# A change to a kernel

A Trainium2 kernel in raw Bass. Each change is traced through the code before it is run; then its result is given, and at the end why.

## The inputs

From the reference program:

~~~python
D_MODEL = 1024
BATCH = 1
SEQ = 256
DEPTH = 2
N_A = DEPTH // 2
N_B = DEPTH - N_A
M_HEADS = 4
M_DQK = 128
M_DV = D_MODEL // M_HEADS
M_CHUNK = 64
M_SPLITS = [M_HEADS * M_DQK, 2 * M_HEADS * M_DQK, 2 * M_HEADS * M_DQK + M_HEADS * M_DV,
            2 * M_HEADS * M_DQK + 2 * M_HEADS * M_DV, 2 * M_HEADS * M_DQK + 2 * M_HEADS * M_DV + M_HEADS]
M_IN = 2 * M_HEADS * M_DQK + 2 * M_HEADS * M_DV + 2 * M_HEADS
A_HEADS = 8
A_DH = D_MODEL // A_HEADS
ROT_DIM = A_DH // 4
ROPE_THETA = 500000.0
MOBA_BLOCK = 256
MOBA_TOPK = 3
Q_BLOCK = 128
D_FF = 2816
CONV_W = 3
EPS = 1e-6
D_CONV = 512
CONV_WIDTH = 31
N_HEADS = 8
D_HEAD_OUT = 64
D_ATTN = N_HEADS * D_HEAD_OUT
D_MIX = D_CONV + D_ATTN
Q_LORA = 256
KV_LORA = 128
N_IDX_HEADS = 8
D_IDX = 64
TOPK_MAX = 256
N_BUCKETS = 32
MAX_DISTANCE = 128
SPLIT_SIZES = (D_CONV, D_CONV, D_CONV, Q_LORA, KV_LORA, D_IDX, N_IDX_HEADS, D_ATTN)
D_IN_PROJ = sum(SPLIT_SIZES)
_drawn_inputs = setup_inputs
def setup_inputs(seed=0):
    out = dict(first_inputs(seed))
    for name, value in second_inputs(seed + 1).items():
        if name != "x":
            out[name + "_2"] = value
    return out
def setup_inputs(seed=0):
    import zlib
    import numpy as np
    out = dict(_drawn_inputs(seed))
    spreads = {}
    factors = {'kv_norm': 3.752,
     'k_norm': 4.663,
     'b_norm': 5.331,
     'b_q_norm': 4.8,
     'f_conv_b': 2.697,
     'conv_b_2': 3.037,
     'conv_ln_b_2': 4.277,
     'conv_ln_g_2': 2.87,
     'q_norm_g_2': 3.891,
     'kv_norm_g_2': 4.371,
     'g_post_2': 2.717}
    for name, (base, spread) in spreads.items():
        noise = np.random.default_rng([zlib.crc32(name.encode()), seed]).standard_normal(out[name].shape)
        drawn = base * np.exp(spread * noise) if base else spread * noise
        out[name] = __import__('jax').numpy.asarray(drawn.astype(out[name].dtype))
    for name, factor in factors.items():
        out[name] = (out[name] * factor).astype(out[name].dtype)
    return out
~~~

## The kernel

This version passes the check below. Parts that the changes do not touch are left out, as marked.

~~~python
from contextlib import ExitStack
import numpy as np
import concourse.bass as bass
from concourse import mybir
F32 = mybir.dt.float32
ALU = mybir.AluOpType
ACT = mybir.ActivationFunctionType
AX = mybir.AxisListType
P = 128
T = 256
TB = T // P
D = 1024
DC = D // P
EPS = 1e-6
M_HEADS, M_DQK, M_DV = 4, 128, 256
# ... lines 16 to 24 left out
KV_LORA = 128
TOPK = 64
IDX_ORDER = ((0, 2), (1, 3), (4, 6), (5, 7), (0, 2, 4, 6), (1, 3, 5, 7))
BUCKETS, MAX_DISTANCE = 32, 128
# ... lines 29 to 32 left out
DIAG = P + T
# ... lines 34 to 42 left out
NCOL = -(-_n // P) * P
# ... lines 44 to 50 left out
NTURN = NCOL // P
# ... lines 52 to 89 left out
    bucket = np.where(dist < exact, dist, np.minimum(large, BUCKETS - 1))
    put("bucket", (np.arange(BUCKETS)[:, None] == bucket[None, :]).astype(np.float32))
    return c
def model(nc, I, out):
    with ExitStack() as ctx:
# ... lines 95 to 97 left out
        def S(name):
            if name not in sems:
                sems[name] = ctx.enter_context(nc.semaphore(name))
            return sems[name]
        ring = sb("ring", [P, RING, 2048])
        fring = sb("fring", [P, 2, 3, 2048])
        work = sb("work", [P, 6 * 2048])
        hT = sb("hT", [P, DC, T])
        xg = sb("xg", [P, DC, T])
        sq = sb("sq", [P, DC, T])
        consts = sb("consts", [P, NCONST])
        cols = sb("cols", [P, NCOL])
        ones = sb("ones", [P, T])
        ms = sb("ms", [P, 2 * T])
        lny = sb("lny", [P, 2 * T])
        nwt = sb("nwt", [P, 2 * T])
        rstd = sb("rstd", [P, 2 * T])
        rcol = sb("rcol", [P, TB])
        sml = sb("sml", [P, 192])
        mod = sb("mod", [P, DEPTH, 24])
        cact = sb("cact", [P, 8])
        pb = [ctx.enter_context(nc.psum_tensor(f"bank{i}", [P, 512], F32)) for i in range(8)]
        def W(a, b):
            return work[:, a:b]
        def pc(name, w, at=0):
            a = CONST[name][0] + at
            return consts[:, a:a + w]
        def col(name, i):
            return cols[:, bass.ds(COLS[name][0] + i, 1)]
        def three(ap, n):
            return ap.rearrange("p (a b) -> p a b", a=n)
        ident = pc("ident", P)
        rbc = rstd[:, 0:T]
        rbc2 = rbc.unsqueeze(1).broadcast_to([P, 2, T])
        m_q, m_k = three(W(0, 1024), 4), three(W(1024, 2048), 4)
# ... lines 133 to 143 stand in the diff
        gain_row = nc.dram_tensor("gain_row", (1, D), F32)
        skewed = nc.dram_tensor("bias_skewed", (8, P * (3 * P + 1)), F32)
        pstage = three(W(0, NCOL), NTURN)
# ... lines 147 to 167 left out
        def spaced(at, step):
            return three(W(at, at + 2 * step), 2)[:, :, 0:P]
# ... lines 170 to 231 left out
        def slot8(n):
            return slot(n).rearrange("p (k n) -> p k n", k=8)
# ... lines 234 to 259 left out
        ring_count, before = [], []
# ... lines 261 to 265 left out
        def arrived(eng, n):
            eng.wait_ge(S(f"ring{place(n)}"), ring_count[n])
        def product(eng, n):
            eng.wait_ge(S("product"), n + 1)
# ... lines 270 to 289 left out
        def _(sp):
            def load(n):
                if before[n] is not None:
                    product(sp, before[n])
                for dst, src in loads[n]:
                    sp.dma_start(dst, src).then_inc(S(f"ring{place(n)}"), 16)
            def load_up(f, i, par, first=False):
                up = I["f_w_up"][f].rearrange("(k p) n -> p k n", p=P)
                if not first:
                    sp.wait_ge(S("up_done"), FF_STEPS * f + i - 1)
                for j, c in enumerate((i * 256, D_FF + i * 256)):
                    sp.dma_start(fring[:, par, j, :].rearrange("p (k n) -> p k n", k=8),
                                 up[:, :, bass.ds(c, 256)]).then_inc(S(f"f_up{par}"), 16)
# ... lines 303 to 324 left out
            sp.dma_start(ident, I["consts"][:, 0:P]).then_inc(S("ident_in"), 16)
            sp.dma_start(a_norm_rows, I["a_norm"].rearrange("l (c p) -> (l c) p", p=P)).then_inc(S("a_in"), 16)
            first_w = cut(I["a_w_in"][0], 0)
            for m, sem in enumerate(("first_w", "x_in1", "x_in2", "ring0")):
                sp.dma_start(slot8(0)[:, 2 * m:2 * m + 2, :], first_w[:, 2 * m:2 * m + 2, :]).then_inc(S(sem), 16)
            for n in range(1, RING):
# ... lines 331 to 340 stand in the diff
            sp.dma_start(bass.AP(skewed, 0, [[row, P], [P * row, 8], [1, 3 * P]]),
                         bass.AP(scratch, 0, [[0, P], [3 * P, 8], [1, 3 * P]])).then_inc(S("bias_skewed"), 16)
            ffn_loads(0)
            sp.wait_ge(S("up_done"), FF_STEPS)
# ... lines 345 to 352 left out
            sp.wait_ge(S("up_done"), 2 * FF_STEPS)
# ... lines 354 to 385 left out
        def _(act):
            done = [0]
            def link(ins):
                done[0] = done[0] + 1
                ins.then_inc(S("act_step"), 1)
                return done[0]
            def after(n):
                act.wait_ge(S("act_step"), n)
# ... lines 394 to 408 left out
            def root(nn, sums_done, logs_done, bank, size, at=0):
                act.wait_ge(S("ss_done"), sums_done)
                if nn >= 1:
                    act.wait_ge(S("rstd_done"), nn)
                nc.scalar.activation(lny[:, at:at + T], bank, ACT.Ln, scale=1.0 / size, bias=sml[:, 180:181])\
                    .then_inc(S("ln_done"), 1)
                act.wait_ge(S("ln_done"), logs_done)
                guess(nn, lny[:, at:at + T], rstd[:, at:at + T])
# ... lines 417 to 433 left out
            for name, first, r, m in PIECES:
                src = I[name] if name in I else flat[name]
                if name in ("kv_norm", "k_norm"):
                    src = src.rearrange("(c p) -> c p", p=P)
                elif name == "conv_w_2":
                    src = src.rearrange("l j (c p) -> (l j c) p", p=P)
                elif name in I:
                    src = src.rearrange("l (c p) -> (l c) p", p=P)
                elif "conv_w" in name:
                    src = src.rearrange("j c p -> (j c) p")
                act.dma_start(pstage[r % P:r % P + m, r // P, :], src[first:first + m, :])\
                    .then_inc(S("param_in"), 16)
            act.dma_start(consts[:, P:NCONST], I["consts"][:, P:NCONST]).then_inc(S("const_in"), 16)
            act.wait_ge(S("preset"), 3)
            w = I["a_w_in"][0].rearrange("(k p) n -> p k n", p=P)
            act.dma_start(m_gw[:, :, 0:4], w[:, :, 3072:3076]).then_inc(S("gw_in"), 16)
            act.dma_start(m_gw[:, :, 32:36], w[:, :, 3076:3080]).then_inc(S("gw_in"), 16)
            act.dma_start(sml[0:4, 160:161], I["a_b_gates"][0, 0, :].unsqueeze(1)).then_inc(S("gw_in"), 16)
            act.dma_start(sml[32:36, 160:161], I["a_b_gates"][0, 1, :].unsqueeze(1)).then_inc(S("gw_in"), 16)
            act.dma_start(sml[0:BUCKETS, 161:169], I["rel_bias_2"]).then_inc(S("const_in"), 16)
            act.dma_start(sml[:, 64:96], I["k_norm"][0:ROT].partition_broadcast(P)).then_inc(S("gbc_in"), 16)
            act.dma_start(sml[:, 96:128], I["b_q_norm"][0, 0:ROT].partition_broadcast(P)).then_inc(S("gbc_in"), 16)
# ... lines 456 to 483 stand in the diff
            def decay(h):
# ... lines 485 to 521 stand in the diff
                    for v in range(2):
                        for c in range(2):
                            n = 22 * v + 2 * i + c
                            nc.scalar.activation(f_t[v][:, c, :], f_u[:, v, c, 0:T], ACT.Identity,
                                                 bias=col(f"f_conv_b{f}", n),
                                                 scale=col(f"f_conv_w{f}", n)).then_inc(S("tap0_done"), 1)
# ... lines 528 to 764 left out
        def _(pe):
# ... lines 766 to 776 left out
            def token(n, bank, x, x_ready=None):
                arrived(pe, n)
                for b in range(TB):
                    for k in range(DC):
                        if b == 0 and x_ready is not None:
                            x_ready(k)
                        last = mm(bank[:, T * b:T * (b + 1)], x[:, k, P * b:P * (b + 1)], slot8(n)[:, k, :],
                                  start=(k == 0), stop=(k == DC - 1))
                last.then_inc(S("product"), 1)
            def ss(n, bank, src=None):
                pe.wait_ge(S("sum_done"), n)
                mm(bank, ones[:, 0:P], sq[:, 0, :] if src is None else src, start=True, stop=True).then_inc(S("ss_done"), 1)
            def token_rstd(bank):
                for b in range(TB):
                    last = nc.tensor.transpose(bank[:, P * b:P * (b + 1)], rstd[:, P * b:P * (b + 1)], ident)
                last.then_inc(S("rcol_turned"), 1)
# ... lines 793 to 806 left out
            nc.tensor.transpose(pb[7][:, 0:8], a_norm_rows, ident[0:8, 0:8]).then_inc(S("a_norm_turned"), 1)
            turn_x(0)
            pe.wait_ge(S("first_w"), 16)
            for k in range(DC):
# ... lines 811 to 814 left out
                pe.wait_ge(S("xg_ready"), k + 1)
                for c in range(2):
                    last = mm(pb[0][:, T * c:T * (c + 1)], slot8(0)[:, k, P * c:P * (c + 1)], xg[:, k, :],
                              start=(k == 0 and c == 0), stop=(k == DC - 1), skip_group_check=True)
            last.then_inc(S("product"), 1)
# ... lines 820 to 872 stand in the diff
            def m_square_sum(h):
# ... lines 874 to 928 stand in the diff
            for m in range(1, 4):
                feat(12 + m, pb[m], m_y)
# ... lines 931 to 937 left out
            def ffn(f, nth):
                g0 = FF_STEPS * f
                def up_plain(g, par, turn, x_ready, between):
                    pe.wait_ge(S(f"f_up{par}"), 32 * turn)
                    for j in range(2):
                        w = fring[:, par, j, :].rearrange("p (k n) -> p k n", k=8)
                        for c in range(2):
                            for k in range(DC):
# ... lines 946 to 949 left out
                                last = mm(pb[6 + j][:, T * c:T * (c + 1)], w[:, k, P * c:P * (c + 1)],
# ... lines 951 to 957 stand in the diff
                            pe.wait_ge(S("u_ready"), g)
                        if first and c == 0:
                            pe.wait_ge(S("x_s_ready"), f + 1)
                        one, two = pb[4 + 2 * c], pb[5 + 2 * c]
                        for bank, at, w, x in ((one, 0, val[:, 0:4], x_s[:, 0:4, 0:P]),
                                               (one, 1, val[:, 4:8], x_s[:, 4:8, 0:P]),
                                               (one, 2, s_2[par], t_x[1]),
                                               (two, 0, s_1[par], t_x[0]),
                                               (two, 1, gate[:, 0:4], t_x[2]),
# ... lines 967 to 979 stand in the diff
                    w = fring[:, par, 2, :].rearrange("p (k n) -> p k n", k=2)
                    for k in range(2):
                        for m in range(DC):
                            last = mm(pb[m // 2][:, T * (m % 2):T * (m % 2 + 1)], w[:, k, P * m:P * (m + 1)],
                                      f_act[:, par, T * k:T * (k + 1)],
                                      start=(first and k == 0 and m % 2 == 0), stop=(end and k == 1),
                                      skip_group_check=True)
# ... lines 987 to 1322 left out
        def _(dve):
            v = nc.vector
            done = [0, 0]
            def link(ins):
                ins.then_inc(S("dve_step"), 1)
                done[1] += 1
                return done[0] + done[1]
            def after(n):
                dve.wait_ge(S("dve_step"), n)
            def then(ins):
                after(link(ins))
            def mean_square(logs_done, bank, dst, size):
                dve.wait_ge(S("ln_done"), logs_done)
                then(v.tensor_scalar(dst, bank, -0.5 / size, -0.5 * EPS, ALU.mult, ALU.add))
# ... lines 1337 to 1362 left out
            def s_forms(par, turn):
                dve.wait_ge(S(f"f_up{par}"), 32 * turn)
                val, gate = [fring[:, par, j, :].rearrange("p (k n) -> p k n", k=8) for j in range(2)]
                n = link(v.tensor_tensor(s_1[par], gate[:, 0:4], gate[:, 4:8], ALU.add))
                v.tensor_tensor(gate[:, 0:4], val[:, 0:4], gate[:, 0:4], ALU.subtract)
                after(n)
                n = link(v.tensor_tensor(s_2[par], s_1[par], val[:, 0:4], ALU.subtract))
                after(n)
                v.tensor_tensor(s_last[par], val[:, 4:8], s_2[par], ALU.subtract).then_inc(S("s_ready"), 1)
# ... lines 1372 to 1376 left out
            for m in range(4):
                dve.wait_ge(S("x_turned"), m + 1)
# ... lines 1379 to 1406 stand in the diff
            then(v.tensor_tensor_scan(B, ones[0:4, :], lf, 0.0, ALU.mult, ALU.add))
            then(v.tensor_tensor(c, rows[0:4, 0, :], B, ALU.subtract))
# ... lines 1409 to 1451 stand in the diff
            r0, r1 = rows[0:4, 0, :], rows[0:4, 1, :]
            then(v.tensor_copy(r0, pb[6][0:4, 0:T]))
# ... lines 1454 to 1456 left out
            then(v.tensor_tensor(r0, r1, r1, ALU.mult))
            then(v.tensor_tensor(r0, r0, pb[6][0:4, T:2 * T], ALU.mult))
# ... lines 1459 to 1494 stand in the diff
                    v.tensor_reduce(mod[:, l, 4 * m:4 * m + 4],
                                    pb[4 + m % 4][:, :].rearrange("p (c k) -> p c k", c=4), AX.X, ALU.add)\
# ... lines 1497 to 1502 left out
            def raw(l, m):
# ... lines 1504 to 1513 left out
            def ffn(f, nth, nn):
# ... lines 1515 to 1518 left out
                for c in range(DC):
                    ins = v.scalar_tensor_tensor(x_s[:, c, :], hT[:, c, :], col("f_norm", DC * f + c), rbc,
# ... lines 1521 to 1523 left out
                x11, x12, x21, x22 = x_s[:, 0:4, 0:P], x_s[:, 0:4, P:T], x_s[:, 4:8, 0:P], x_s[:, 4:8, P:T]
# ... lines 1525 to 1528 left out
                v.tensor_tensor(t_x[3], x21, t_x[1], ALU.subtract).then_inc(S("t_ready"), 1)
                def plain_out(g):
                    dve.wait_ge(S("up_done"), g + 1)
                    for q in range(2):
                        ins = v.tensor_tensor(f_u[:, q, :, 2:2 + T], three(pb[6 + q][:, :], 2), rbc2, ALU.mult)
                    ins.then_inc(S("u_ready"), 1)
                def products_out(g):
# ... lines 1536 to 1547 stand in the diff
                        then(v.tensor_tensor(f_u43[c], f_u2[c].unsqueeze(1).broadcast_to([P, 2, P]),
                                             three(two[:, 0:2 * P], 2), ALU.add))
                        v.tensor_tensor(spaced(at + P, 516 - P), f_u43[c], three(two[:, 2 * P:4 * P], 2), ALU.add)
                        ins = v.tensor_tensor(f_u[:, 1, c, 2 + P:2 + T], f_u43[c][:, 1, :], two[:, 0:P], ALU.add)
                    ins.then_inc(S("u_ready"), 1)
                def step(g, i, par, ada=None, plain=False, turn=None):
# ... lines 1554 to 1560 left out
                    for tap in (1, 2):
                        marks = [] if tap == 1 else marks
                        new = []
                        for q in (1, 0):
                            for c in range(2):
# ... lines 1566 to 1570 left out
                                ins = v.scalar_tensor_tensor(f_t[q][:, c, :], f_u[:, q, c, tap:tap + T],
# ... lines 1572 to 1635 left out
            v.tensor_copy(rcol[:, 1:2], pb[7][:, P:P + 1]).then_inc(S("rcol_done"), 1)
# ... lines 1637 to 1935 left out
~~~

## The check

Each version is built for the chip and then run in the instruction-level simulator with its race detector on. The run must end, and the outputs must be finite and agree with the reference within bounds. A version can fail by a data race, a semaphore race, a deadlock, NaN or inf, wrong values, a read of memory that it has not written, or a refusal by the build. The simulator fills memory that was never written with NaN and refuses most reads of bytes that still belong to an earlier tile. The race detector takes semaphore waits and drains, with what follows from them, as order. Queue order serves between TensorE's matmuls and transposes, except in the row-tile case below; on another engine it does not order a compute instruction's write after an earlier compute instruction's read, whatever the distance. It also counts as data races, when nothing orders them, two engines on one PSUM bank and 32-partition quadrant, reads included; two matmuls from different row tiles of one tiling mode into one bank and quadrant; and two Pool instructions in which different Q7 cores both read or both write the same 16 partitions, the cores being counted from each operand's start partition. A wait on an engine's compute instruction covers its earlier compute instructions. Most reads of SBUF or PSUM bytes last written under another tensor's name are refused, padding included.

## Change 1, to the kernel above

~~~diff
--- before.py
+++ after.py
@@ -133,11 +133,24 @@
         m_v = three(W(2048, 4096), TB)
         m_o = three(W(4096, 6144), DC)
         m_num = three(W(6144, 8192), DC)
+        m_oc = [W(4096 + 1024 * i, 5120 + 1024 * i).rearrange("p (j c t) -> p j c t", j=2, c=2) for i in range(2)]
         m_gw = W(8192, 8704).rearrange("p (k n) -> p k n", k=DC)
-        m_e = [W(8704 + 384 * i, 9088 + 384 * i) for i in range(2)]
+        m_e = [W(8704, 9088), W(9088, 9472), lny[:, 0:384], nwt[:, 0:384]]
         m_pt = [W(9472 + 384 * i, 9856 + 384 * i) for i in range(2)]
         m_y = three(W(0, 2048), DC)
-        M_O_BANK = (7, 7, 2, 3)
+        M_PAIRS = ((2, 3), (4, 5), (6, 7), (8, 9), (10, 11))
+        K_BANK = ((2, 3), (4, 5))
+        V_BANK = ((6, 4, 5, 0), (6, 2, 3, 7))
+        O_HALF_BANK = ((0, 1), (7, 4))
+        NUM_BANK = (4, 5, 2, 3)
+        SPREAD_BANK = (4, 5)
+        F_BANK = (5, 2)
+        K_RAW, V_RAW, O_RAW = (6144, 7168), 6144, (8192, 9216)
+        fr1 = fring[:, 1, :, :].rearrange("p a b -> p (a b)")
+        m_s1 = [fr1[:, 3072 * i:3072 * i + 1024].rearrange("p (k n) -> p k n", k=4) for i in range(2)]
+        m_s2 = [fr1[:, 3072 * i + 1024:3072 * i + 2048].rearrange("p (k n) -> p k n", k=4) for i in range(2)]
+        m_sl = [fr1[:, 3072 * i + 2048:3072 * i + 3072].rearrange("p (k n) -> p k n", k=4) for i in range(2)]
+        m_t = [fring[:, 0, 2, 512 * i:512 * i + 512].rearrange("p (k n) -> p k n", k=4) for i in range(4)]
         m_sqn = sq[:, 0:4, :]
         rows = W(9856, 11904)[0:36, :].rearrange("p (a t) -> p a t", a=8)
         scratch = nc.dram_tensor("bias_rows", (8, 3 * P), F32)
@@ -331,10 +344,14 @@
                 if n == 4:
                     sp.wait_ge(S("param_in"), 16 * len(PIECES))
                 load(n)
+            load_up(0, 0, 0, True)
+            for n in range(8, 16):
+                load(n)
+            product(sp, 11)
+            load_up(0, 1, 1, True)
             for i in (0, 1):
-                load_up(0, i, i, True)
                 load_down(0, i, i, True)
-            for n in range(8, 20):
+            for n in range(16, 20):
                 load(n)
             sp.wait_ge(S("rows_out"), 16)
             row = 3 * P + 1
@@ -456,28 +473,38 @@
             act.wait_ge(S("x_turned"), 4)
             act.wait_ge(S("h_ready"), 4)
             squares(0)
+            def first_out(u, dst, bank):
+                act.wait_ge(S("three_done"), u + 1)
+                nc.scalar.activation(dst, bank, ACT.Copy).then_inc(S("p1_out"), 1)
+            for c in range(2):
+                first_out(c, W(K_RAW[c] + 512, K_RAW[c] + 640), pb[K_BANK[c][0]][:, 0:P])
             act.wait_ge(S("params_turned"), 2)
-            nc.scalar.activation(cols[:, 0:512], pb[4][:, :], ACT.Copy).then_inc(S("cols_done"), 1)
-            nc.scalar.activation(cols[:, 512:NCOL], pb[5][:, 0:NCOL - 512], ACT.Copy)\
+            nc.scalar.activation(cols[:, 0:512], pb[6][:, :], ACT.Copy).then_inc(S("cols_done"), 1)
+            nc.scalar.activation(cols[:, 512:NCOL], pb[7][:, 0:NCOL - 512], ACT.Copy)\
                 .then_inc(S("cols_done"), 1)
-            root(0, 1, 1, pb[5][:, 0:T], D)
+            root(0, 1, 1, pb[7][:, 0:T], D)
             act.wait_ge(S("rowsT_done"), 1)
-            nc.scalar.activation(work[0:8, 11904:12160], pb[6][0:8, 0:T], ACT.Copy, scale=KV_LORA ** 0.5)\
+            nc.scalar.activation(work[0:8, 11904:12160], pb[3][0:8, 0:T], ACT.Copy, scale=KV_LORA ** 0.5)\
                 .then_inc(S("rows_done"), 1)
             act.wait_ge(S("rows_done"), 1)
             act.wait_ge(S("preset"), 4)
             act.dma_start(scratch.ap(), work[0:8, 11904:12288]).then_inc(S("rows_out"), 16)
+            def v_first_out(p):
+                if p == 1:
+                    act.wait_ge(S("m_raw"), 3)
+                first_out(2 + p, W(V_RAW + 1536, V_RAW + 1792), pb[V_BANK[p][0]][:, T * p:T * (p + 1)])
+            def v_scaled(p):
+                act.wait_ge(S("m_raw"), 3 + p)
+                act.wait_ge(S("rcol_done"), 1)
+                raw = W(V_RAW, V_RAW + 1024).rearrange("p (j b n) -> p j b n", j=2, b=TB)
+                for b in range(TB):
+                    nc.scalar.activation(three(m_v[:, b, 512 * p:512 * p + 512], 2), raw[:, :, b, :],
+                                         ACT.Copy, scale=rcol[:, b:b + 1]).then_inc(S("m_v_out"), 1)
+            v_first_out(0)
             act.wait_ge(S("fabs_done"), 1)
             after(link(nc.scalar.activation(rows[32:36, 2, :], rows[32:36, 1, :], ACT.Exp, scale=-1.0)))
             nc.scalar.activation(rows[32:36, 3, :], rows[32:36, 2, :], ACT.Ln, bias=1.0)\
                 .then_inc(S("fln_done"), 1)
-            for s in range(4):
-                product(act, 4 + s)
-                if s == 0:
-                    act.wait_ge(S("rcol_done"), 1)
-                for b in range(TB):
-                    nc.scalar.activation(m_v[:, b, 256 * s:256 * s + 256], pb[(6 + s) % 8][:, 256 * b:256 * b + 256],
-                                         ACT.Copy, scale=rcol[:, b:b + 1]).then_inc(S("m_v_out"), 1)
             act.wait_ge(S("m_rows_done"), 1)
             nc.scalar.activation(rows[0:4, 3, :], rows[0:4, 2, :], ACT.Exp, scale=-1.0)\
                 .then_inc(S("floor_done"), 1)
@@ -485,37 +512,48 @@
                 act.wait_ge(S("m_tmp"), h + 1)
                 if h == 0:
                     act.wait_ge(S("ccol_done"), 1)
-                e = m_e[h % 2]
+                e = m_e[h]
                 nc.scalar.activation(e[:, 0:T], e[:, 0:T], ACT.Exp, bias=sml[:, h:h + 1])\
                     .then_inc(S("m_exp"), 1)
                 nc.scalar.activation(e[:, T:DIAG], e[:, T:DIAG], ACT.Exp, bias=sml[:, 4 + h:5 + h])\
                     .then_inc(S("m_exp"), 1)
             def numer(h):
                 act.wait_ge(S("m_num_done"), h + 1)
-                bank = pb[h % 2][:, :].rearrange("p (a b) -> p a b", a=2)
+                bank = three(pb[NUM_BANK[h]][:, :], 2)
                 nc.scalar.activation(m_num[:, 2 * h:2 * h + 2, :], bank, ACT.Copy).then_inc(S("m_num_out"), 1)
                 if h >= 2:
                     act.wait_ge(S("m_sqs"), h - 1)
                 nc.scalar.activation(m_sqn[:, 2 * (h % 2):2 * (h % 2) + 2, :], bank, ACT.Square)\
                     .then_inc(S("m_num_out"), 1)
-            decay(0)
-            decay(1)
-            numer(0)
-            decay(2)
-            decay(3)
-            for h in range(1, 4):
+            v_scaled(0)
+            for h in range(4):
+                decay(h)
+            v_first_out(1)
+            v_scaled(1)
+            for h in range(4):
                 numer(h)
+            def o_first_out(u):
+                at = O_RAW[u % 2] + 512
+                first_out(4 + u, W(at, at + P), pb[O_HALF_BANK[u % 2][0]][:, 0:P])
+            def o_sigmoid(u):
+                act.wait_ge(S("m_o_scaled"), u + 1)
+                x = m_oc[u // 2][:, :, u % 2, :]
+                nc.scalar.activation(x, x, ACT.Sigmoid).then_inc(S("m_o_gate"), 1)
+            o_first_out(0)
+            o_first_out(1)
             root_of_ms(1, rows[0:4, 5, :], rows[0:4, 6, :], rows[0:4, 7, :])
             tables(SIGMOID)
-            for h in range(4):
-                act.wait_ge(S("m_o_scaled"), h + 1)
-                nc.scalar.activation(m_o[:, 2 * h:2 * h + 2, :], m_o[:, 2 * h:2 * h + 2, :], ACT.Sigmoid)\
-                    .then_inc(S("m_o_gate"), 1)
+            o_sigmoid(0)
+            o_sigmoid(1)
+            o_first_out(2)
+            o_sigmoid(2)
+            o_first_out(3)
+            o_sigmoid(3)
             def ffn(f):
                 def step(g, i, par, plain=False):
                     if not plain:
                         for c in range(2):
-                            act.wait_ge(S("up_three"), 2 * (g - 1 - f) + c + 1)
+                            act.wait_ge(S("three_done"), 8 + 2 * (g - 1 - f) + c + 1)
                             nc.scalar.activation(f_p1[c], pb[4 + 2 * c][:, 0:P], ACT.Copy).then_inc(S("p1_out"), 1)
                     act.wait_ge(S("u_ready"), g + 1)
                     act.wait_ge(S("act_ready"), g)
@@ -820,53 +858,79 @@
             pe.wait_ge(S("preset"), 2)
             pe.wait_ge(S("h_ready"), 4)
             feat(1, pb[1], xg)
-            feat(2, pb[2], xg)
+            x11, x12, x21, x22 = xg[:, 0:4, 0:P], xg[:, 0:4, P:T], xg[:, 4:8, 0:P], xg[:, 4:8, P:T]
+            def factors(p, i):
+                val, gate = [slot8(n) for n in M_PAIRS[p]]
+                return ((val[:, 0:4], x11), (val[:, 4:8], x21), (m_s2[p % 2], m_t[1]), (m_s1[p % 2], m_t[0]),
+                        (gate[:, 0:4], m_t[2]), (m_sl[p % 2], x22), (gate[:, 4:8], m_t[3]))[i]
+            def by_features(p, c, banks, which):
+                for i in which:
+                    w, x = factors(p, i)
+                    dst = pb[banks[0]][:, P * i:P * i + P] if i < 3 else pb[banks[1]][:, P * (i - 3):P * (i - 2)]
+                    for k in range(4):
+                        last = mm(dst, w[:, k, P * c:P * (c + 1)], x[:, k, :], start=(k == 0), stop=(k == 3))
+                return last
+            def by_tokens(p, i, dst):
+                w, x = factors(p, i)
+                for k in range(4):
+                    last = mm(dst, x[:, k, :], w[:, k, :], start=(k == 0), stop=(k == 3))
+                return last
+            def sums_ready(p):
+                pe.wait_ge(S("s_ready"), p + 1)
+                pe.wait_ge(S("t_ready"), 1)
+            arrived(pe, 2)
+            for c in range(2):
+                by_features(0, c, K_BANK[c], (0, 1))
+            sums_ready(0)
+            for c in range(2):
+                by_features(0, c, K_BANK[c], (2,)).then_inc(S("three_done"), 1)
+                last = by_features(0, c, K_BANK[c], (3, 4, 5, 6))
+                if c == 0:
+                    last.then_inc(S("seven_done"), 1)
+                else:
+                    last.then_inc(S("product"), 2)
             pe.wait_ge(S("param_in"), 16 * len(PIECES))
-            for bank, r0, r1 in ((pb[4], 0, 4), (pb[5], 4, NTURN)):
+            for bank, r0, r1 in ((pb[6], 0, 4), (pb[7], 4, NTURN)):
                 for r in range(r0, r1):
                     last = nc.tensor.transpose(bank[:, P * (r - r0):P * (r - r0 + 1)], pstage[:, r, :], ident)
                 last.then_inc(S("params_turned"), 1)
-            feat(3, pb[3], xg)
             pe.wait_ge(S("cols_done"), 2)
-            ss(1, pb[5][:, 0:T])
-            pe.wait_ge(S("const_in"), 32)
-            mm(pb[6][0:8, 0:3 * P], sml[0:BUCKETS, 161:169], pc("bucket", 3 * P)[0:BUCKETS, :],
-               start=True, stop=True).then_inc(S("rowsT_done"), 1)
             pe.wait_ge(S("gw_in"), 64)
             for k in range(DC):
-                last = mm(pb[4][0:64, 0:T], m_gw[:, k, :], xg[:, k, :], start=(k == 0), stop=(k == DC - 1))
+                o = 64 * (k % 2)
+                last = mm(pb[7][o:o + 64, T:2 * T], m_gw[:, k, :], xg[:, k, :], start=(k < 2), stop=(k >= DC - 2),
+                          skip_group_check=True)
             last.then_inc(S("m_gate_proj"), 1)
+            ss(1, pb[7][:, 0:T])
+            pe.wait_ge(S("const_in"), 32)
+            pe.wait_ge(S("m_raw"), 1)
+            mm(pb[3][0:8, 0:3 * P], sml[0:BUCKETS, 161:169], pc("bucket", 3 * P)[0:BUCKETS, :],
+               start=True, stop=True).then_inc(S("rowsT_done"), 1)
+            half = (slice(0, T), slice(T, 2 * T))
+            arrived(pe, 4)
+            first, second, third, fourth = [pb[i] for i in V_BANK[0]]
+            by_tokens(1, 0, first[:, half[0]])
+            pe.wait_ge(S("m_raw"), 2)
+            by_tokens(1, 1, second[:, half[0]])
+            sums_ready(1)
+            by_tokens(1, 2, second[:, half[1]]).then_inc(S("three_done"), 1)
+            by_tokens(1, 3, third[:, half[0]])
             pe.wait_ge(S("rstd_done"), 1)
-            token_rstd(pb[5])
-            pe.wait_ge(S("rows_done"), 1)
-            token(4, pb[6], xg)
-            token(5, pb[7], xg)
-            pe.wait_ge(S("m_q_out"), 2)
-            token(6, pb[0], xg)
-            token(7, pb[1], xg)
-            pe.wait_ge(S("m_rows_done"), 1)
-            pe.wait_ge(S("rcol_done"), 1)
-            for b in range(TB):
-                last = nc.tensor.transpose(pb[5][:, 4 * b:4 * b + 4], rows[0:4, 5, P * b:P * (b + 1)],
-                                           pc("ident", 4)[0:4, :])
-            last.then_inc(S("ccol_turned"), 1)
+            token_rstd(pb[2])
+            by_tokens(1, 4, third[:, half[1]])
+            pe.wait_ge(S("m_q_out"), 1)
+            by_tokens(1, 5, fourth[:, half[0]])
+            by_tokens(1, 6, fourth[:, half[1]]).then_inc(S("product"), 2)
             head_row = pc("head_row", 4 * P)[0:4, :]
-            def spread(h, row, sem):
-                last = mm(pb[4 + h // 2][:, T * (h % 2):T * (h % 2 + 1)], head_row[:, P * h:P * (h + 1)], row,
+            def spread(h, banks, row, sem):
+                last = mm(pb[banks[h // 2]][:, T * (h % 2):T * (h % 2 + 1)], head_row[:, P * h:P * (h + 1)], row,
                           start=True, stop=True)
                 if h % 2:
                     last.then_inc(S(sem), 1)
-            spread(0, rows[0:4, 6, :], "m_spread")
-            spread(1, rows[0:4, 6, :], "m_spread")
-            pe.wait_ge(S("ccol_done"), 1)
-            spread(2, rows[0:4, 6, :], "m_spread")
-            spread(3, rows[0:4, 6, :], "m_spread")
             def m_scores(h):
-                if h == 0:
-                    pe.wait_ge(S("m_k_out"), 2)
                 if h >= 2:
                     pe.wait_ge(S("m_p"), h - 1)
-                bank = pb[2 + h % 2]
+                bank = pb[h % 2]
                 mm(bank[:, 0:T], m_k[:, h, 0:P], m_q[:, h, :], start=True, stop=True)
                 mm(bank[:, T:DIAG], m_k[:, h, P:T], m_q[:, h, P:T], start=True, stop=True)\
                     .then_inc(S("m_scores"), 1)
@@ -874,55 +938,84 @@
                 pe.wait_ge(S("m_sqs"), h + 1)
                 mm(pb[6][0:4, T:2 * T], pc("head_col", 16)[:, 4 * h:4 * h + 4], m_sqn[:, 2 * (h % 2), :],
                    start=False, stop=(h == 3), skip_group_check=True).then_inc(S("m_sums"), 1)
+            arrived(pe, 6)
+            first, second, third, fourth = [pb[i] for i in V_BANK[1]]
+            by_tokens(2, 0, first[:, half[1]])
+            pe.wait_ge(S("rcol_done"), 1)
+            by_tokens(2, 1, second[:, half[0]])
+            sums_ready(2)
+            by_tokens(2, 2, second[:, half[1]]).then_inc(S("three_done"), 1)
+            pe.wait_ge(S("rows_done"), 1)
+            by_tokens(2, 3, third[:, half[0]])
+            by_tokens(2, 4, third[:, half[1]])
+            pe.wait_ge(S("m_rows_done"), 1)
+            by_tokens(2, 5, fourth[:, half[0]])
+            pe.wait_ge(S("m_raw"), 3)
+            for b in range(TB):
+                last = nc.tensor.transpose(pb[6][:, 4 * b:4 * b + 4], rows[0:4, 5, P * b:P * (b + 1)],
+                                           pc("ident", 4)[0:4, :])
+            last.then_inc(S("ccol_turned"), 1)
+            for h in range(M_HEADS):
+                spread(h, SPREAD_BANK, rows[0:4, 6, :], "m_spread")
+            pe.wait_ge(S("m_k_out"), 2)
             m_scores(0)
             m_scores(1)
+            by_tokens(2, 6, fourth[:, half[1]]).then_inc(S("product"), 2)
+            m_scores(2)
+            m_scores(3)
             for h in range(M_HEADS):
+                if h % 2 == 0:
+                    pe.wait_ge(S("m_v_out"), h + 2)
                 if h == 0:
-                    pe.wait_ge(S("m_v_out"), 8)
-                if h < 2:
-                    if h > 0:
-                        pe.wait_ge(S("m_o_scaled"), h)
-                    feat(8 + h, pb[M_O_BANK[h]], xg)
+                    pe.wait_ge(S("p1_out"), 4)
+                    pe.wait_ge(S("m_tmp"), 4)
                 pe.wait_ge(S("m_p"), h + 1)
                 pt = m_pt[h % 2]
                 sel = pc("head_col", 16)[:, 4 * h:4 * h + 4]
                 mm(pb[6][0:4, 0:T], sel, pt[:, 0:T], start=(h == 0), stop=False, skip_group_check=True)
                 mm(pb[6][0:4, P:T], sel, pt[:, T:DIAG], start=False, stop=(h == 3), skip_group_check=True)
-                if h >= 2:
-                    pe.wait_ge(S("m_num_out"), 2 * (h - 1))
+                bank = pb[NUM_BANK[h]]
                 for c in range(2):
                     o = T * c
                     at = M_DV * h + P * c
-                    mm(pb[h % 2][:, o:o + T], m_v[:, 0, at:at + P], pt[:, 0:T], start=True, stop=False)
-                    last = mm(pb[h % 2][:, o + P:o + T], m_v[:, 1, at:at + P], pt[:, T:DIAG],
+                    mm(bank[:, o:o + T], m_v[:, 0, at:at + P], pt[:, 0:T], start=True, stop=False)
+                    last = mm(bank[:, o + P:o + T], m_v[:, 1, at:at + P], pt[:, T:DIAG],
                               start=False, stop=True)
                 last.then_inc(S("m_num_done"), 1)
-                if h < 2:
-                    m_scores(h + 2)
                 if h >= 1:
                     m_square_sum(h - 1)
-            def gate_product(h, c, ks):
-                for k in ks:
-                    last = mm(pb[M_O_BANK[h]][:, T * c:T * (c + 1)], slot8(8 + h)[:, k, P * c:P * (c + 1)], xg[:, k, :],
-                              start=(k == 0), stop=(k == DC - 1))
-                return last
-            arrived(pe, 10)
-            gate_product(2, 0, range(DC))
-            m_square_sum(3)
-            gate_product(2, 1, range(DC)).then_inc(S("product"), 1)
-            arrived(pe, 11)
-            gate_product(3, 0, range(DC))
-            gate_product(3, 1, range(4))
+            def gate_half(u):
+                p, c = 3 + u // 2, u % 2
+                if u == 1:
+                    pe.wait_ge(S("m_num_out"), 2)
+                if u >= 2:
+                    pe.wait_ge(S("m_raw"), 3 + u)
+                if c == 0:
+                    arrived(pe, M_PAIRS[p][0])
+                by_features(p, c, O_HALF_BANK[c], (0, 1))
+                sums_ready(p)
+                by_features(p, c, O_HALF_BANK[c], (2,)).then_inc(S("three_done"), 1)
+                if u == 0:
+                    m_square_sum(3)
+                last = by_features(p, c, O_HALF_BANK[c], (3, 4, 5, 6))
+                if c == 0:
+                    last.then_inc(S("seven_done"), 1)
+                else:
+                    last.then_inc(S("product"), 2)
+            gate_half(0)
+            gate_half(1)
+            gate_half(2)
             pe.wait_ge(S("rstd_done"), 2)
-            for h in range(4):
-                spread(h, rows[0:4, 7, :], "f_spread")
-            gate_product(3, 1, range(4, DC)).then_inc(S("product"), 1)
             pe.wait_ge(S("m_num_out"), 8)
+            for h in range(M_HEADS):
+                spread(h, F_BANK, rows[0:4, 7, :], "f_spread")
+            gate_half(3)
             arrived(pe, 12)
-            for pair in range(4):
-                pe.wait_ge(S("m_y_done"), pair + 1)
+            pe.wait_ge(S("m_raw"), 7)
+            for i, pair in enumerate(((0, 1), (2, 3), (4, 6), (5, 7))):
+                pe.wait_ge(S("m_y_done"), i + 1)
                 for c in range(2):
-                    for k in (2 * pair, 2 * pair + 1):
+                    for k in pair:
                         last = mm(pb[0][:, T * c:T * (c + 1)], slot8(12)[:, k, P * c:P * (c + 1)], m_y[:, k, :],
                                   start=(k == 0 and c == 0), stop=(k == DC - 1), skip_group_check=True)
             last.then_inc(S("product"), 1)
@@ -951,7 +1044,7 @@
                                           xg[:, k, :], start=(k == 0), stop=(k == DC - 1))
                     last.then_inc(S("up_done"), 1)
                 def up(g, par, first=False):
-                    pe.wait_ge(S("s_ready"), g - f)
+                    pe.wait_ge(S("s_ready"), 5 + g - f)
                     val, gate = [fring[:, par, j, :].rearrange("p (k n) -> p k n", k=8) for j in range(2)]
                     for c in range(2):
                         if c == 1 or not first:
@@ -967,13 +1060,13 @@
                                                (two, 2, s_last[par], x_s[:, 4:8, P:T]),
                                                (two, 3, gate[:, 4:8], t_x[3])):
                             if first and c == 0 and x is t_x[1]:
-                                pe.wait_ge(S("t_ready"), f + 1)
+                                pe.wait_ge(S("t_ready"), f + 2)
                             for k in range(4):
                                 last = mm(bank[:, P * at:P * (at + 1)], w[:, k, P * c:P * (c + 1)], x[:, k, :],
                                           start=(k == 0), stop=(k == 3))
                             if bank is one and at == 2:
-                                last.then_inc(S("up_three"), 1)
-                        last.then_inc(S("up_chunk" if c == 0 else "up_done"), 1)
+                                last.then_inc(S("three_done"), 1)
+                        last.then_inc(S("seven_done" if c == 0 else "up_done"), 1)
                 def down(g, par, turn, first=False, end=False):
                     pe.wait_ge(S(f"f_down{par}"), 16 * turn)
                     pe.wait_ge(S("act_ready"), g + 1)
@@ -1379,28 +1472,87 @@
                 for c in range(2):
                     v.tensor_scalar(xg[:, 2 * m + c, :], pb[X_BANK[m]][:, T * c:T * c + T],
                                     a_norm_cols[:, 2 * m + c:2 * m + c + 1], None, ALU.mult).then_inc(S("xg_ready"), 1)
+            def m_sums_of(p):
+                val, gate = [slot8(n) for n in M_PAIRS[p]]
+                for n in M_PAIRS[p]:
+                    arrived(dve, n)
+                if p >= 2:
+                    product(dve, M_PAIRS[p - 2][1])
+                s1, s2, sl = m_s1[p % 2], m_s2[p % 2], m_sl[p % 2]
+                n = link(v.tensor_tensor(s1, gate[:, 0:4], gate[:, 4:8], ALU.add))
+                v.tensor_tensor(gate[:, 0:4], val[:, 0:4], gate[:, 0:4], ALU.subtract)
+                after(n)
+                n = link(v.tensor_tensor(s2, s1, val[:, 0:4], ALU.subtract))
+                after(n)
+                v.tensor_tensor(sl, val[:, 4:8], s2, ALU.subtract).then_inc(S("s_ready"), 1)
+            def halves_out(u, at, banks, all_done):
+                one, two = pb[banks[0]], pb[banks[1]]
+                p1, u2, u43 = W(at + 512, at + 640), W(at + 640, at + 768), three(W(at + 768, at + 1024), 2)
+                dve.wait_ge(S("p1_out"), u + 1)
+                n = link(v.tensor_tensor(spaced(at, 640), p1.unsqueeze(1).broadcast_to([P, 2, P]),
+                                         three(one[:, P:3 * P], 2), ALU.add))
+                all_done()
+                after(n)
+                then(v.tensor_tensor(u43, u2.unsqueeze(1).broadcast_to([P, 2, P]), three(two[:, 0:2 * P], 2), ALU.add))
+                v.tensor_tensor(three(W(at + P, at + 3 * P), 2), u43, three(two[:, 2 * P:4 * P], 2), ALU.add)
+                v.tensor_tensor(W(at + 3 * P, at + 4 * P), u43[:, 1, :], two[:, 0:P], ALU.add)\
+                    .then_inc(S("m_raw"), 1)
+            def k_out(c):
+                halves_out(c, K_RAW[c], K_BANK[c],
+                           (lambda: dve.wait_ge(S("seven_done"), 1)) if c == 0 else (lambda: product(dve, 3)))
+            def v_out(p):
+                first, second, third, fourth = [pb[i] for i in V_BANK[p]]
+                at = V_RAW
+                p1, u2, u43 = W(at + 1536, at + 1792), W(at + 1792, at + 2048), three(W(at + 1024, at + 1536), 2)
+                dve.wait_ge(S("p1_out"), 3 + p)
+                if p == 1:
+                    dve.wait_ge(S("m_v_out"), 2)
+                n = link(v.tensor_tensor(three(W(at, at + 2 * 1792), 2)[:, :, 0:T],
+                                         p1.unsqueeze(1).broadcast_to([P, 2, T]), three(second[:, :], 2), ALU.add))
+                product(dve, M_PAIRS[1 + p][1])
+                after(n)
+                then(v.tensor_tensor(u43, u2.unsqueeze(1).broadcast_to([P, 2, T]), three(third[:, :], 2), ALU.add))
+                v.tensor_tensor(three(W(at + T, at + 3 * T), 2), u43, three(fourth[:, :], 2), ALU.add)
+                v.tensor_tensor(W(at + 3 * T, at + 4 * T), u43[:, 1, :], third[:, 0:T], ALU.add)\
+                    .then_inc(S("m_raw"), 1)
+            x11, x12, x21, x22 = xg[:, 0:4, 0:P], xg[:, 0:4, P:T], xg[:, 4:8, 0:P], xg[:, 4:8, P:T]
+            dve.wait_ge(S("xg_ready"), DC)
+            n = link(v.tensor_tensor(m_t[0], x12, x11, ALU.subtract))
+            v.tensor_tensor(m_t[2], x22, x12, ALU.subtract)
+            after(n)
+            then(v.tensor_tensor(m_t[1], x22, m_t[0], ALU.subtract))
+            v.tensor_tensor(m_t[3], x21, m_t[1], ALU.subtract).then_inc(S("t_ready"), 1)
+            m_sums_of(0)
             residual_norm(0)
+            k_out(0)
+            m_sums_of(1)
+            k_out(1)
             dve.wait_ge(S("cols_done"), 2)
             then(v.tensor_copy(sml[:, 128:129], cols[:, COLS["k_norm"][0]:COLS["k_norm"][0] + 1]))
             then(v.tensor_copy(sml[:, 129:130], cols[:, COLS["b_q_norm"][0]:COLS["b_q_norm"][0] + 1]))
             v.memset(sml[0:ROT, 128:130], 1.0).then_inc(S("ada_free"), 2)
-            mean_square(1, pb[5][:, 0:T], ms[:, 0:T], D)
+            mean_square(1, pb[7][:, 0:T], ms[:, 0:T], D)
             newton(0, ms[:, 0:T], rbc, nwt[:, 0:T])
-            for m in range(4):
+            for m in range(2):
                 product(dve, m)
-                dst = (m_q, m_k)[m // 2][:, 2 * (m % 2):2 * (m % 2) + 2, :]
-                v.scalar_tensor_tensor(dst, three(pb[m][:, :], 2), M_DQK ** -0.5 if m < 2 else 1.0, rbc2,
-                                       ALU.mult, ALU.mult).then_inc(S("m_q_out" if m < 2 else "m_k_out"), 1)
+                v.scalar_tensor_tensor(m_q[:, 2 * m:2 * m + 2, :], three(pb[m][:, :], 2), M_DQK ** -0.5, rbc2,
+                                       ALU.mult, ALU.mult).then_inc(S("m_q_out"), 1)
+            m_sums_of(2)
+            dve.wait_ge(S("rcol_turned"), 1)
+            v.tensor_copy(rcol[:, 0:1], pb[2][:, 0:1])
+            v.tensor_copy(rcol[:, 1:2], pb[2][:, P:P + 1]).then_inc(S("rcol_done"), 1)
+            for c in range(2):
+                dve.wait_ge(S("m_raw"), c + 1)
+                v.tensor_tensor(W(1024, 2048).rearrange("p (j c t) -> p j c t", j=2, c=2)[:, :, c, :],
+                                three(W(K_RAW[c], K_RAW[c] + 512), 2), rbc2, ALU.mult).then_inc(S("m_k_out"), 1)
             dve.wait_ge(S("m_gate_proj"), 1)
             for a in (0, 32):
-                r = rows[a:a + 4, 0, :]
-                then(v.tensor_tensor(r, pb[4][a:a + 4, 0:T], rstd[a:a + 4, 0:T], ALU.mult))
-                then(v.tensor_scalar(r, r, sml[a:a + 4, 160:161], None, ALU.add))
+                r, odd = rows[a:a + 4, 0, :], rows[a:a + 4, 7, :]
+                v.tensor_tensor(r, pb[7][a:a + 4, T:2 * T], rstd[a:a + 4, 0:T], ALU.mult)
+                then(v.tensor_tensor(odd, pb[7][64 + a:68 + a, T:2 * T], rstd[64 + a:68 + a, 0:T], ALU.mult))
+                then(v.scalar_tensor_tensor(r, odd, sml[a:a + 4, 160:161], r, ALU.add, ALU.add))
             f = rows[32:36, 0, :]
             v.scalar_tensor_tensor(rows[32:36, 1, :], f, -1.0, f, ALU.mult, ALU.max).then_inc(S("fabs_done"), 1)
-            dve.wait_ge(S("rcol_turned"), 1)
-            v.tensor_copy(rcol[:, 0:1], pb[5][:, 0:1])
-            v.tensor_copy(rcol[:, 1:2], pb[5][:, P:P + 1]).then_inc(S("rcol_done"), 1)
             dve.wait_ge(S("fln_done"), 1)
             lf, B, c, M = rows[0:4, 1, :], rows[0:4, 4, :], rows[0:4, 5, :], rows[0:4, 6, :]
             then(v.scalar_tensor_tensor(lf, f, 0.0, rows[32:36, 3, :], ALU.min, ALU.subtract))
@@ -1409,43 +1561,44 @@
             then(v.tensor_tensor_scan(M, c, c, 0.0, ALU.max, ALU.max))
             then(v.tensor_tensor(rows[0:4, 2, :], B, M, ALU.add))
             v.tensor_scalar(M, M, -1.0, None, ALU.mult).then_inc(S("m_rows_done"), 1)
+            v_out(0)
             dve.wait_ge(S("ccol_turned"), 1)
-            v.tensor_copy(sml[:, 0:8], pb[5][:, 0:8]).then_inc(S("ccol_done"), 1)
+            v.tensor_copy(sml[:, 0:8], pb[6][:, 0:8]).then_inc(S("ccol_done"), 1)
             def m_decay(h):
                 dve.wait_ge(S("m_spread"), h // 2 + 1)
-                if h >= 2:
-                    dve.wait_ge(S("m_p"), h - 1)
-                src = pb[4 + h // 2][:, T * (h % 2):T * (h % 2 + 1)]
-                e = m_e[h % 2]
+                src = pb[SPREAD_BANK[h // 2]][:, T * (h % 2):T * (h % 2 + 1)]
+                e = m_e[h]
                 v.tensor_tensor(e[:, 0:T], src, pc("mask_st", T), ALU.add)
                 v.tensor_tensor(e[:, T:DIAG], src[:, P:T], pc("mask_st", P), ALU.add).then_inc(S("m_tmp"), 1)
-            def m_output_gate(h):
-                product(dve, 8 + h)
-                v.tensor_tensor(m_o[:, 2 * h:2 * h + 2, :], three(pb[M_O_BANK[h]][:, :], 2), rbc2, ALU.mult)\
-                    .then_inc(S("m_o_scaled"), 1)
-            m_decay(0)
-            m_decay(1)
             def m_probs(h):
                 dve.wait_ge(S("m_exp"), 2 * h + 2)
                 dve.wait_ge(S("m_scores"), h + 1)
                 if h >= 2:
                     dve.wait_ge(S("m_num_done"), h - 1)
-                v.tensor_tensor(m_pt[h % 2], pb[2 + h % 2][:, 0:DIAG], m_e[h % 2], ALU.mult)\
+                v.tensor_tensor(m_pt[h % 2], pb[h % 2][:, 0:DIAG], m_e[h], ALU.mult)\
                     .then_inc(S("m_p"), 1)
             def m_squares(h):
                 dve.wait_ge(S("m_num_out"), 2 * h + 2)
                 x = m_sqn[:, 2 * (h % 2):2 * (h % 2) + 2, :]
                 v.tensor_tensor(x[:, 0, :], x[:, 0, :], x[:, 1, :], ALU.add).then_inc(S("m_sqs"), 1)
+            def o_out(u):
+                at = O_RAW[u % 2]
+                halves_out(4 + u, at, O_HALF_BANK[u % 2],
+                           (lambda: dve.wait_ge(S("seven_done"), 2 + u // 2)) if u % 2 == 0
+                           else (lambda: product(dve, 9 + u - 1)))
+                dve.wait_ge(S("m_raw"), 5 + u)
+                v.tensor_tensor(m_oc[u // 2][:, :, u % 2, :], three(W(at, at + 512), 2), rbc2, ALU.mult)\
+                    .then_inc(S("m_o_scaled"), 1)
+            for h in range(M_HEADS):
+                m_decay(h)
             m_probs(0)
-            m_decay(2)
             m_probs(1)
-            m_output_gate(0)
-            m_squares(0)
-            m_decay(3)
+            m_sums_of(3)
+            v_out(1)
             m_probs(2)
-            m_output_gate(1)
+            m_sums_of(4)
             m_probs(3)
-            for h in range(1, 4):
+            for h in range(4):
                 m_squares(h)
             dve.wait_ge(S("m_sums"), 4)
             dve.wait_ge(S("floor_done"), 1)
@@ -1459,36 +1612,37 @@
             v.tensor_scalar(rows[0:4, 5, :], r0, 1.0 / M_DV, EPS, ALU.mult, ALU.add).then_inc(S("ms_done"), 1)
             a, y, t = rows[0:4, 5, :], rows[0:4, 7, :], rows[0:4, 2, :]
             dve.wait_ge(S("ms_done"), 1)
-            m_output_gate(2)
+            o_out(0)
             dve.wait_ge(S("guess_done"), 2)
             then(v.tensor_scalar(a, a, -0.5, None, ALU.mult))
             newton(1, a, y, t, by=r1)
+            o_out(1)
             def m_scaled(h):
                 dve.wait_ge(S("f_spread"), h // 2 + 1)
                 dve.wait_ge(S("m_num_out"), 8)
                 x = m_num[:, 2 * h:2 * h + 2, :]
-                src = pb[4 + h // 2][:, T * (h % 2):T * (h % 2 + 1)].unsqueeze(1).broadcast_to([P, 2, T])
+                src = pb[F_BANK[h // 2]][:, T * (h % 2):T * (h % 2 + 1)].unsqueeze(1).broadcast_to([P, 2, T])
                 return link(v.tensor_tensor(x, x, src, ALU.mult))
-            def m_gated(h, scaled):
+            def m_gated(chunks, scaled, gates):
                 after(scaled)
-                dve.wait_ge(S("m_o_gate"), h + 1)
-                for c in (2 * h, 2 * h + 1):
+                dve.wait_ge(S("m_o_gate"), gates)
+                for c in chunks:
                     ins = v.scalar_tensor_tensor(m_y[:, c, :], m_num[:, c, :], col("a_h_norm", c), m_o[:, c, :],
                                                  ALU.mult, ALU.mult)
                 ins.then_inc(S("m_y_done"), 1)
-            first, second = m_scaled(0), m_scaled(1)
-            m_gated(0, first)
-            third = m_scaled(2)
-            m_gated(1, second)
-            fourth = m_scaled(3)
-            m_gated(2, third)
-            m_output_gate(3)
-            m_gated(3, fourth)
-            s_forms(1, 1)
+            scaled = [m_scaled(h) for h in range(M_HEADS)]
+            m_gated((0, 1), scaled[0], 2)
+            o_out(2)
+            m_gated((2, 3), scaled[1], 2)
+            m_gated((4, 6), scaled[3], 3)
+            o_out(3)
+            m_gated((5, 7), scaled[3], 4)
             for m in range(4):
                 product(dve, 12 + m)
                 add_pair(m, pb[m])
                 gained(1, xg, "f_norm", "xg_ready", pairs=[m])
+                if m == 0:
+                    s_forms(1, 1)
             def modulation(l, m0, m1):
                 for m in range(m0, m1):
                     dve.wait_ge(S("ada_turned"), 6 * l + m + 1)
@@ -1536,12 +1690,12 @@
                     for c in range(2):
                         one, two = pb[4 + 2 * c], pb[5 + 2 * c]
                         at = 8192 + 258 * c + 2
-                        dve.wait_ge(S("p1_out"), 2 * (g - 1 - f) + c + 1)
+                        dve.wait_ge(S("p1_out"), 8 + 2 * (g - 1 - f) + c + 1)
                         n = link(v.tensor_tensor(spaced(at, f_quads[c] - at),
                                                  f_p1[c].unsqueeze(1).broadcast_to([P, 2, P]),
                                                  three(one[:, P:3 * P], 2), ALU.add))
                         if c == 0:
-                            dve.wait_ge(S("up_chunk"), g - f)
+                            dve.wait_ge(S("seven_done"), 3 + g - f)
                         else:
                             dve.wait_ge(S("up_done"), g + 1)
                         after(n)
~~~

### Trace

1. Hunks in order.
- Setup: `m_oc` over work 4096..6144, four `m_e`, bank tables, raw areas at 6144 and 8192, `m_s1/m_s2/m_sl` in fring par 1, `m_t` in `fring[:,0,2]`.
- SP: `load_up(0,0)` moves early; `load_up(0,1)` and the down loads wait for product 11.
- ACT: `first_out` on `three_done`/`p1_out`, cols from banks 6 and 7, `v_scaled`, halved output gates.
- PE: seven-product forms for pairs (2,3) to (10,11), gate projection in bank 7, bias rows in bank 3, V in banks (6,4,5,0) and (6,2,3,7), numerators in 4,5,2,3, gate halves in (0,1) and (7,4).
- FFN: offsets 5, 8, 3 and `f + 2` on renamed semaphores.
- DVE: `m_sums_of`, `halves_out`, `v_out`, `o_out`, reordered gating, later `s_forms`.

2. Do the counts agree? `three_done`: K gives 1, 2; V gives 3, 4; gates give 5 to 8; the first FFN product step (g=1, f=0) waits for 8+0+1 = 9. `seven_done`: K c=0 gives 1, gates u=0 and u=2 give 2 and 3; the FFN waits for 3+1 = 4. `s_ready`: five pairs, then the FFN waits for 6. `t_ready`: 1, then `f + 2`. `product`: 1, 2, then +2 per pair gives 4, 6, 8, 10, 12; `product(dve, 9 + u - 1)` asks for 10 at u=1 and 12 at u=3. These all match.

3. Fring reuse. `product(sp, 11)` stands before `load_up(0, 1, 1, True)` and both down loads. Product 12 follows PE's last reads of `m_s*` and `m_t`, and PE had waited on DVE's writes through `s_ready` and `t_ready`. Within the par-1 buffers, pair p waits for product of pair p-2. No overwrite is open here. The full `before` table is left out.

4. K banks. PE writes bank 2 at offsets 0, 128, 256, signals `three_done` 1, and then uses bank 3. ACT reads bank 2, and DVE reads it only after `p1_out` 1. Bank 3 is read after `seven_done` 1. Banks 4 and 5 follow the same pattern with `product(dve, 3)`. The bias rows enter bank 3 after `m_raw` 1.

5. Gate projection. Outputs lie at partitions 0..63 and 64..127 of `pb[7][:, T:2T]`, with both first matmuls starting. The later `ss` starts in bank 7 when both groups are complete, so cleared bits do no harm. DVE adds the odd half through `rows[..., 7, :]`. Inputs at 64+a share a quadrant start, and `then` covers both writes before the sum. The values hold.

6. V pair 0. `by_tokens(1, 0, first[:, half[0]])` writes bank 6 after `cols_done` 2. Bank 4 waits for `m_raw` 2, which covers bank 5 too; bank 0 waits for `m_q_out` 1. After product 2 of this pair, `three_done` becomes 3. ACT then reads through `v_first_out(0)`: `first_out(2, ..., pb[6][:, 0:T])`, giving `p1_out` 3.

7. What does PE do next in bank 6? After `by_tokens(1, 6, ...)` come `arrived(pe, 6)` and `by_tokens(2, 0, first[:, half[1]])`, where `first` is again `pb[6]`. This writes columns 256..511 on all 128 partitions. The columns are disjoint from ACT's read, but the bank and quadrants are the same. The Trainium skill's PSUM page states that two engines on one bank and quadrant collide whatever the columns, TensorE write against ScalarE read included.

8. Does any wait order ACT's read before that PE write? PE's waits between `three_done` 3 and the write are these:
- `rstd_done` 1: from DVE's `newton(0)`, which needs ACT's `root(0)`. In ACT's stream `root(0)` stands before `v_first_out(0)`.
- `m_q_out` 1: from DVE after that newton and product 0, with no `p1_out` 3 before it.
- `arrived(pe, 6)`: a weight DMA. Slot 6 is loaded in the initial ring fill, and its semaphore carries nothing from ACT's read.

Earlier waits cannot carry it either, since the ACT read itself waits for `three_done` 3. `rcol_done` comes after the write, and its DVE producer waits only for `rcol_turned`. `rows_done` also comes after the write, and its ACT instruction precedes `v_first_out(0)`.

9. Could the opposite order be enforced, PE's write first? ACT's read waits for `three_done` 3 only, which is signalled by pair 1. The next `three_done` comes after the second pair's third product. So neither order holds. ACT has the row copy, the `preset` wait and the scratch DMA issue before its read, while PE has matmuls into other banks; timing is no order.

10. Which later wait would first cover the read? `m_rows_done` depends on `fln_done`, issued by ACT after `v_first_out(0)`, but PE takes it only before `by_tokens(2, 5, ...)`. DVE takes `p1_out` 3 in `v_out(0)`, and PE meets that through `m_raw` 3, again after the write. The conflict is therefore a finding. Its omission contrasts with `pe.wait_ge(S("p1_out"), 4)` before the numerator sums in bank 6.

11. Bank 6 afterwards. The ccol transposes wait for `m_raw` 3. ACT's second V read follows `decay`, which waits for `ccol_done`, so DVE's read of columns 0..7 is ordered before it. The sums wait for `p1_out` 4. These are closed.

12. Remaining banks. Bank 2 is reused after `rcol_done`, bank 3 after `rows_done`, bank 7 after `m_rows_done`. Spread banks 4 and 5 follow `m_raw` 3; numerators there follow `m_tmp` 4, and banks 2 and 3 follow `m_v_out` 4, which follows `m_raw` 4. Gate banks 0 and 1 follow `m_p` 4, bank 4 follows `m_num_out` 2, and later halves wait for `m_raw` 5 and 6.

13. Raw areas. `O_RAW[1]` covers 9216..10240 and overlaps `m_pt` and rows 0 and 1. `o_out(1)` comes after `newton(1, ..., by=r1)`, and its `u43` write follows an `after` on a later DVE instruction. Row 0's last read is covered by `ms_done`. ACT's p1 at 9728..9856 follows `three_done` 6, after PE's `m_pt` reads. `m_e[2]` and `m_e[3]` are reused after the guess and newton, and exp writes follow `m_tmp`. No fault appears.

14. Progress. `v_out(1)` needs product 8, which needs `m_raw` 3 and `m_k_out` 2, both earlier on DVE, and the first two scores, earlier on PE. `m_scores(2)` needs `m_p` 1, issued before `v_out(1)`. ACT's second V read needs `m_raw` 3 and the decays. No cycle shows.

15. Weighing. The values and counts look right and no hang shows. The one fault is the unordered bank 6 pair: ACT's copy of columns 0..255 against PE's `by_tokens(2, 0, ...)`. No printed wait orders it on any schedule, and the detector judges by bank and quadrant, so the forecast is a reported data race. What keeps some chance of passing is only the left-out helper `mm` and its neighbours.

Verdict before the run: it fails with a data race (chance of passing: 6 in 100).

### Result

The version failed with a data race.

~~~text
PsumBankConflict: PSUM bank conflict (core 0): PE WRITE(bank6) and the earlier Activation READ(bank6) both use PSUM bank 6, partitions 0-31, and nothing orders them: the earlier instruction is Activation instruction #54 and engine PE is only synchronized with Activation instructions through #51.
Prior Instruction I-521 : ACT Activation wait:S[three_done]>=3 out=[dt.float32@work_set+7680:[[12288, 128], [1, 256]]] in=[dt.float32@bank6_set:[[512, 128], [1, 256]], 0, 1, 0] func=ActivationFunctionType.Copy  update:S[p1_out]++1
Current Instruction I-1795 :  PE Matmult wait:S[ring6]>=16 out=[dt.float32@bank6_set+256:[[512, 128], [1, 256]]] in=[dt.float32@ring_set+12288:[[16384, 128], [1, 256]], dt.float32@xg_set:[[2048, 128], [1, 128]]] start_tensor_calc=True stop_tensor_calc=False tile_size=(128, 128) tile_position=(0, 0) 
~~~

## Trying a fix

Steps 7 and 8 found it: Activation #54 is `v_first_out(0)`, PE's bank 6 write is `by_tokens(2, 0, ...)`, and #51 falls short. PE needs `p1_out` 3. Likewise `numer(0)` overwrites raw values that `v_scaled(1)` reads; only `m_v_out` 4 covers those reads.

~~~diff
--- before.py
+++ after.py
@@ -520,4 +520,6 @@
             def numer(h):
                 act.wait_ge(S("m_num_done"), h + 1)
+                if h == 0:
+                    act.wait_ge(S("m_v_out"), 4)
                 bank = three(pb[NUM_BANK[h]][:, :], 2)
                 nc.scalar.activation(m_num[:, 2 * h:2 * h + 2, :], bank, ACT.Copy).then_inc(S("m_num_out"), 1)
@@ -941,4 +943,5 @@
             arrived(pe, 6)
             first, second, third, fourth = [pb[i] for i in V_BANK[1]]
+            pe.wait_ge(S("p1_out"), 3)
             by_tokens(2, 0, first[:, half[1]])
             pe.wait_ge(S("rcol_done"), 1)
~~~

The third `p1_out` increment completes with ACT's bank 6 read, so PE's write follows it. ACT reaches that read from `three_done` 3 and earlier work, so no cycle forms. `m_v_out` totals 4, and both increments of `v_scaled(1)` stand before `numer(0)` in ACT's stream, so that wait ends too. No count changes. The remaining risk is a later fault hidden behind the first, especially in the FFN's left-out buffers. Chance of passing: 77 in 100.

The patched version passed the check.

The run confirms that the patched version passes, and it was not run on a chip. The patch cures the bank 6 fault. The `m_v_out` wait was never run alone, so no run shows its need; it covers `numer(1)` too. The overlap of ACT's copy with PE's next product in that bank is given up. PE's `m_v_out` wait at `h == 0`, raised to 4, was another place for the second wait.

## Why change 1 failed

The deciding rule stands in the check's text: two engines on one PSUM bank and quadrant need an order, whatever the columns. Before the change, the V products took whole banks 6, 7, 0 and 1, and PE's sums came back to bank 6 only after `m_v_out` 8.

The second wait rests on another rule of that text: outside TensorE, queue order does not put a compute instruction's write after an earlier compute instruction's read. No run reported that pair.

A chip would be exposed too. The Trainium skill's PSUM page reports that a TensorE write and a ScalarE read on one bank and quadrant, when they coincide, raise `PSUM_COLLISION` and mostly give the reader wrong data, disjoint columns included. Whether the two would coincide in this kernel is not run.

The trace in hindsight. The forecast was right, by the right pair: steps 7 and 8 decided it.

Step 13 is false by the check's rule: "No fault appears." `v_scaled(1)` reads work 6144 to 7168, and `numer(0)` and `numer(1)` write `m_num` at 6144 to 6656 and 6656 to 7168 on the same engine. They wait for `m_num_done` 1 and 2, for which PE had required only `m_v_out` 2, not 4. Step 15's "The one fault" is false too: by that rule there are two. The second was not run alone; the patched version removes it with `act.wait_ge(S("m_v_out"), 4)`.

Step 1 is false in a detail that did not decide the case: `load_up(0, 0, 0, True)` does not move early. It was already the first load after the initial ring fill; what changes is that loads 8 to 15 now come before the other FFN loads. Nor are all the FFN's semaphores renamed: `s_ready`, `t_ready` and `p1_out` keep their names.

Step 3 left the `before` table open, and step 15 left `mm` open; the message shows that `mm` added no wait ordering the bank 6 pair.

To carry over. When a PSUM bank is split between successive products, check that the later write and every other engine's read of the earlier half in the same quadrants are ordered, since disjoint columns do not separate them. When an engine other than TensorE writes again over bytes that it has read, check that a wait or a drain, directly or through another engine, orders the last read before the new write.
